# A change to a kernel

A Trainium2 kernel in raw Bass. Each change is traced through the code before it is run; then its result is given, and at the end why.

## The inputs

From the reference program:

~~~python
D_MODEL = 1024
BATCH = 1
SEQ = 512
DEPTH = 1
DEC_BATCH = 8
DEC_SEQ = 1
PAST_LEN = 4096
PAGE_SIZE = 128
N_HEADS_A = 4
DK_A = 128
DV_A = 256
MLSTM_CHUNK = 128
D_B = 1024
N_GROUPS_B = 4
DG_B = D_B // N_GROUPS_B
CHUNK_B = 128
D_FF = 2816
CONV_W = 3
EPS = 1e-6
P_IN = 2 * N_HEADS_A * DK_A + 2 * N_HEADS_A * DV_A + 2 * N_HEADS_A + 2 * D_B + 2 * D_MODEL
kernel_name = "hybrid_mlstm_gmlp_convffn_step"
_drawn_inputs = setup_inputs
def setup_inputs(seed: int = 0) -> dict:
    key = jax.random.key(seed)
    ks = jax.random.split(key, 24)
    nrm = jax.random.normal
    f32 = jnp.float32
    inp = {}
    inp['x_prompt'] = nrm(ks[0], (BATCH, SEQ, D_MODEL), f32)
    inp['x_sample'] = nrm(ks[1], (DEC_BATCH, DEC_SEQ, D_MODEL), f32)
    inp['state_mlstm_C'] = 0.5 * nrm(ks[2], (DEPTH, DEC_BATCH, N_HEADS_A, DV_A, DK_A), f32)
    inp['state_mlstm_n'] = 0.5 * nrm(ks[3], (DEPTH, DEC_BATCH, N_HEADS_A, DK_A), f32)
    inp['state_mlstm_m'] = nrm(ks[4], (DEPTH, DEC_BATCH, N_HEADS_A), f32)
    inp['state_ffn_conv'] = nrm(ks[5], (DEPTH, DEC_BATCH, CONV_W - 1, 2 * D_FF), f32)
    inp['w_in'] = nrm(ks[6], (DEPTH, D_MODEL, P_IN), f32) * D_MODEL ** -0.5
    inp['b_igate'] = -1.0 + 0.1 * nrm(ks[7], (DEPTH, N_HEADS_A), f32)
    inp['b_fgate'] = 3.0 + 0.1 * nrm(ks[8], (DEPTH, N_HEADS_A), f32)
    inp['g_norm1'] = 1.0 + 0.05 * nrm(ks[9], (DEPTH, D_MODEL), f32)
    inp['g_vnorm'] = 1.0 + 0.05 * nrm(ks[10], (DEPTH, D_B), f32)
    inp['w_spatial'] = 0.5 * nrm(ks[11], (DEPTH, N_GROUPS_B, CHUNK_B, CHUNK_B), f32) * CHUNK_B ** -0.5
    inp['b_spatial'] = 1.0 + 0.1 * nrm(ks[12], (DEPTH, N_GROUPS_B, CHUNK_B), f32)
    inp['w_branch_a'] = nrm(ks[13], (DEPTH, N_HEADS_A * DV_A, D_MODEL), f32) * (N_HEADS_A * DV_A) ** -0.5
    inp['w_branch_b'] = nrm(ks[14], (DEPTH, D_B, D_MODEL), f32) * D_B ** -0.5
    inp['w_out'] = nrm(ks[15], (DEPTH, D_MODEL, D_MODEL), f32) * D_MODEL ** -0.5
    inp['g_norm2'] = 1.0 + 0.05 * nrm(ks[16], (DEPTH, D_MODEL), f32)
    inp['w_up'] = nrm(ks[17], (DEPTH, D_MODEL, 2 * D_FF), f32) * D_MODEL ** -0.5
    inp['conv_w'] = nrm(ks[18], (DEPTH, CONV_W, 2 * D_FF), f32) * CONV_W ** -0.5
    inp['conv_b'] = 0.02 * nrm(ks[19], (DEPTH, 2 * D_FF), f32)
    inp['w_down'] = nrm(ks[20], (DEPTH, D_FF, D_MODEL), f32) * D_FF ** -0.5
    inp['g_final'] = 1.0 + 0.05 * nrm(ks[21], (D_MODEL,), f32)
    return inp
def setup_inputs(seed=0):
    import zlib
    import numpy as np
    out = dict(_drawn_inputs(seed))
    spreads = {}
    factors = {'conv_b': 4.364}
    for name, (base, spread) in spreads.items():
        noise = np.random.default_rng([zlib.crc32(name.encode()), seed]).standard_normal(out[name].shape)
        drawn = base * np.exp(spread * noise) if base else spread * noise
        out[name] = __import__('jax').numpy.asarray(drawn.astype(out[name].dtype))
    for name, factor in factors.items():
        out[name] = (out[name] * factor).astype(out[name].dtype)
    return out
~~~

## The kernel

This version passes the check below. Parts that the changes do not touch are left out, as marked.

~~~python
from contextlib import ExitStack
import concourse.bass as bass
from concourse import mybir
F32 = mybir.dt.float32
F32R = mybir.dt.float32r
ALU = mybir.AluOpType
ACT = mybir.ActivationFunctionType
AX_X = mybir.AxisListType.X
P = 128
D_MODEL, SEQ, NB = 1024, 512, 8
NH, DK, DV = 4, 128, 256
NG, D_FF, CONV_W = 4, 2816, 3
# ... lines 13 to 18 stand in the diff
DVA = DV + 1
BIG = -3.0e38
S_GATE = 0
S_VB = S_GATE + 1
S_Q = S_VB + 8
S_U = S_Q + NH
S_K = S_U + 8
S_V = S_K + NH
S_O = S_V + 8
S_BY = S_O + 8
S_AY = S_BY + 16
S_WO = S_AY + 16
S_UP = S_WO + 8
S_DN = S_UP + 2 * FT
DN_CUTS = (0, 8, 15, 22)
N_SLOTS = S_DN + 3 * KT
Y_DVE = 5
B_VB, B_SP, B_K, B_V, B_UNIT = 0, 8, 16, 20, 28
ROWB = 2 * NH * DK
ROW = ROWB + 4 * NH
class At:
    def __init__(self, c, i=None, s=0):
        self.c, self.i, self.s = c, i, s
    def __call__(self, extra=0):
        return self.c + extra if self.i is None else self.i * self.s + (self.c + extra)
    def half(self, extra=0):
        return self.c // 2 + extra if self.i is None else self.i * (self.s // 2) + (self.c // 2 + extra)
    def plus(self, k):
        return At(self.c + k, self.i, self.s)
def hybrid_layer(nc, ins, outs):
    with ExitStack() as ctx:
# ... lines 50 to 53 left out
        def at(name, shape, offset, dt=F32):
            return nc.alloc_sbuf_tensor_at(name, shape, dt, offset=base + offset)
        def sb(name, shape, dt=F32):
            return ctx.enter_context(nc.sbuf_tensor(name, shape, dt))
# ... lines 58 to 76 stand in the diff
        nmx = at("nmx", [NH, NH, SEQ], 5 * XB + 4096)
        d_arg = at("d_arg", [P, SEQ], 5 * XB + 12288)
        d_exp = at("d_exp", [P, SEQ], 5 * XB + 14336)
        srows = at("srows", [NB, ROW], 4 * XB + 8320)
        tq = [at(f"tq{t}", [P, KT, DK], 4 * XB + 8320 + 4160 * t) for t in range(2)]
        n_s = at("n_s", [NB, NH * DK], 4 * XB + 12480)
        n_t = at("n_t", [NB, NH * DK], 4 * XB + 14528)
        hah = at("hah", [P, KT, TOK], 4 * XB, F32R)
        hal = at("hal", [P, KT, TOK], 5 * XB, F32R)
        so = at("so", [P, KT, TOK], 5 * XB)
# ... lines 87 to 91 left out
        up = [at(f"up{t}", [P, 2 + TOK], F0 + 6688 + 2112 * t) for t in range(2)]
        conv = [at(f"conv{t}", [P, TOK], F0 + 10912 + 2080 * t) for t in range(2)]
        silu = at("silu", [P, TOK], F0 + 15072)
        rbc2 = at("rbc2", [P, TOK], F0 + 17152)
# ... lines 96 to 100 left out
        merged = at("merged", [P, KT, TOK], M0)
        x1 = at("x1", [P, KT, TOK], M0)
        Q0 = 7 * XB
        qT = at("qT", [P, NH, TOK], Q0)
# ... lines 105 to 111 left out
        bcum = at("bcum", [NH, SEQ], G0 + 6240)
        mmax = at("mmax", [NH, SEQ], G0 + 8288)
        g3 = at("g3", [P, SEQ], G0 + 10336)
        lfe = at("lfe", [NH, TOK], G0 + 12384)
# ... lines 116 to 121 stand in the diff
        wlo = [at(f"wlo{t}", [P, KT * P], R0 + 16384 + 4096 * t, F32R) for t in range(2)]
# ... lines 123 to 136 left out
        ftmp = [nc.alloc_sbuf_tensor_at(f"ftmp{t}", [P, TOK], F32, offset=ftmp_at + 2080 * t) for t in range(2)]
# ... lines 138 to 185 left out
        nd = sb("nd", [P, 2, 3])
# ... lines 187 to 192 stand in the diff
        s_const = sem("consts_loaded")
# ... lines 194 to 200 left out
        s_xu = sem("x_gain_lo")
        s_r1 = sem("x_scale_ready")
        s_raw = sem("vb_scaled")
# ... lines 204 to 212 left out
        evac = [sem(f"bank_emptied{t}") for t in range(2)]
# ... lines 214 to 232 left out
        s_srow = sem("sample_rows")
# ... lines 234 to 256 left out
        s_m = sem("merged_lo")
# ... lines 258 to 260 left out
        s_x2 = sem("x2_lo")
        s_acc = sem("norm2_sums")
        s_ss2 = sem("norm2_broadcast")
        s_std2 = sem("norm2_std")
        s_ffl = sem("ffn_consts_loaded")
        s_scv = sem("sample_conv_ready")
# ... lines 267 to 272 stand in the diff
        s_al = sem("hidden_lo")
        s_nc = sem("conv_rows_kept")
        s_x2f = sem("result_ready")
# ... lines 276 to 286 left out
        def evacuated(eng, n):
            eng.wait_ge(evac[n.c % 2], n.half(2))
        block = ctx.enter_context(nc.Block())
        @block.sync
        def _(sp):
# ... lines 292 to 338 left out
            for a in range(2):
                h = slice(a * HALF, (a + 1) * HALF)
                for ready_, count, j0, j1 in ((s_y, 2, 0, 2), (s_y, Y_DVE, 2, Y_DVE), (s_yp, KT - Y_DVE, Y_DVE, KT)):
                    sp.wait_ge(ready_, a * (Y_DVE if ready_ is s_y else KT - Y_DVE) + count)
# ... lines 343 to 345 left out
        def _(act):
            def A(out, in_, func=ACT.Copy, **kw_):
                return act.activation(out, in_, func, **kw_)
            def split(n, width=KT * P):
                p = n.c % 2
                act.wait_ge(w_loaded[p], n.half(1) * 16)
                if n.c >= 2:
                    act.wait_ge(done, n())
                A(whi[p][:, 0:width], raw[p][:, 0:width]).then_inc(w_hi, 1)
# ... lines 355 to 357 left out
                act.wait_ge(done, 1)
# ... lines 359 to 367 stand in the diff
            act.dma_start(x0[:, 4:6, :], ins["x_all"][:, 4:6, :]).then_inc(s_x[2], 16)
# ... lines 369 to 372 left out
            for k in range(KT):
# ... lines 374 to 380 left out
                A(xuh[:, k, :], x0[:, k, :], scale=gains[:, 0, k:k + 1]).then_inc(s_xuh, 1)
# ... lines 382 to 384 left out
            A(both(rbc1[:, :]), aux[:, :, 0:HALF], ACT.Sqrt, bias=eps[:, :], scale=1.0 / D_MODEL).then_inc(s_std, 1)
            def normed_hi(k):
                act.wait_ge(s_xr, k + 1)
                A(xh[:, k, :], x0[:, k, :], scale=gains[:, 0, k:k + 1]).then_inc(s_xh, 1)
            def scaled_vb(j):
                act.wait_ge(s_raw, j + 1)
                A(gvs[:, j, :], ftmp[j][:, SEQ:TOK], ACT.Gelu_apprx_tanh)
                act.drain()
                A(ftmp[j][:, :], ftmp[j][:, :], ACT.Gelu_apprx_tanh).then_inc(evac[(S_VB + j) % 2], 1)
# ... lines 394 to 404 left out
            def vb_step(i, t):
                n = At(S_VB + t, i, 2)
                split(n.plus(2))
                apart()
# ... lines 409 to 415 stand in the diff
            A(lfe[:, :], fg[:, :], ACT.Abs, bias=gb[:, 1:2])
            act.drain()
            A(lfe[:, :], lfe[:, :], ACT.Exp, scale=-1.0)
# ... lines 419 to 424 left out
            def q_step(j):
                n = At(S_Q + j)
                if j == 2:
                    act.wait_ge(s_vsr, 1)
# ... lines 429 to 435 stand in the diff
                n = At(S_U + t, i, 2)
                j = i * 2 + t
                split(n.plus(2))
                apart()
                ready(n)
                if first:
                    act.wait_ge(tr_done, B_VB + 7 + t)
# ... lines 443 to 449 stand in the diff
            for t in range(2):
# ... lines 451 to 462 left out
            A(hbh[:, :, SEQ:TOK], us[:, :, :]).then_inc(s_hbh, 1)
            def k_side(h):
                act.wait_ge(s_darg, h + 1)
                A(d_exp[:, :], d_arg[:, :], ACT.Exp).then_inc(s_de, 1)
                for c in range(NC):
                    a = A(wq[:, c * P:(c + 1) * P], aux[:, 1, c * P:(c + 1) * P], ACT.Exp, bias=mpb[:, c, h:h + 1])
                a.then_inc(s_wq, 1)
                A(k_tok[:, :, h, :], trp[h % 2][:, :, :]).then_inc(tre[h % 2], 1)
            for h in range(NH):
# ... lines 472 to 474 left out
                split(n.plus(2))
                ready(n)
                if h < 2:
                    act.wait_ge(s_hbl, 9)
# ... lines 479 to 485 stand in the diff
                act.wait_ge(tr_done, b(1))
                A(v_tok[:, :, i, t * P:(t + 1) * P], trp[t][:, :, :]).then_inc(tre[t], 1)
            def v_step(i, t, first=False):
                n = At(S_V + t, i, 2)
# ... lines 490 to 493 left out
                split(n.plus(2))
                apart()
# ... lines 496 to 502 stand in the diff
            A(srows[:, 0:512], aux[0:NB, 0, :])
# ... lines 504 to 510 left out
            def o_step(i, t):
# ... lines 512 to 516 left out
                for f in range(KT):
                    a = A(kv[:, f, :], rows[t][:, (f // 2) * DK:(f // 2 + 1) * DK], scale=wv[:, b, f:f + 1])
                a.then_inc(s_kv, 1)
# ... lines 520 to 526 stand in the diff
            act.wait_ge(s_p, 1)
            A(hah[:, :, SEQ:TOK], so[:, :, SEQ:TOK]).then_inc(s_hah, 1)
            with act.Fori(0, NC) as c:
                for t in range(4):
# ... lines 531 to 534 left out
                    split(n.plus(2))
                    if t % 2 == 0:
# ... lines 537 to 543 stand in the diff
                        .then_inc(s_hah, 1)
# ... lines 545 to 551 stand in the diff
                A(mh[:, i, :], merged[:, i, :]).then_inc(s_mh, 1)
            with act.Fori(0, KT // 2) as i:
                for t in range(2):
# ... lines 555 to 558 left out
                    A(x2h[:, i * 2 + t, :], x1[:, i * 2 + t, :], scale=gains[:, 2, bass.ds(i * 2 + t, 1)]).then_inc(s_x2h, 1)
            def up_step(i, first=False, last=False):
                for t in range(2):
                    width = (DN_CUTS[t + 1] - DN_CUTS[t]) * P if last else KT * P
                    n = At(S_UP + t, i, 2)
                    if first and t == 0:
                        act.wait_ge(s_ss2, 1)
# ... lines 566 to 578 left out
                A(acth[:, i, :], silu[:, :]).then_inc(s_ah, 1)
# ... lines 580 to 589 left out
            def dn_result(i, t):
                j = i * 2 + t
                apart()
                act.wait_ge(s_x2f, j + 1)
                act.wait_ge(s_accf, j + 1)
                A(sqa[:, :], x1[:, j, :], ACT.Square).then_inc(s_sqf, 1)
# ... lines 596 to 604 left out
            for a in range(2):
                h = slice(a * HALF, (a + 1) * HALF)
                act.wait_ge(s_x2f, KT + a)
                A(sqa[:, h], x1[:, KT - 1, h], ACT.Square).then_inc(s_sqf, 1)
# ... lines 609 to 612 left out
            A(xg[:, KT - 1, :], x1[:, KT - 1, :], scale=gains[:, 3, KT - 1:KT]).then_inc(s_xg, 1)
        @block.vector
        def _(dve):
            TT, TS, STT = dve.tensor_tensor, dve.tensor_scalar, dve.scalar_tensor_tensor
# ... lines 617 to 622 left out
                dve.wait_ge(done, n(2))
# ... lines 624 to 630 stand in the diff
            dve.memset(nd[:, :, :], 0.0).then_inc(evac[1], 1)
# ... lines 632 to 635 left out
            for r in range(KT // 2):
# ... lines 637 to 642 left out
                for k in (2 * r, 2 * r + 1):
                    dve.wait_ge(s_xuh, k + 1)
                    STT(xul[:, k, :], x0[:, k, :], gains[:, 0, k:k + 1], xuh[:, k, :].bitcast(F32),
                        ALU.mult, ALU.subtract).then_inc(s_xu, 1)
            low(At(1))
            dve.wait_ge(s_std, 1)
            dve.reciprocal(rbc1[:, :], rbc1[:, :]).then_inc(s_r1, 1)
# ... lines 650 to 656 stand in the diff
                STT(xl[:, k, :], x0[:, k, :], gains[:, 0, k:k + 1], xh[:, k, :].bitcast(F32),
# ... lines 658 to 664 stand in the diff
            scaled_vb(0)
# ... lines 666 to 691 left out
            def gate_outputs():
# ... lines 693 to 696 left out
                last = mmax[:, :].rearrange("h (c t) -> h c t", c=NC)[:, :, P - 1]
# ... lines 698 to 706 left out
            def vb_side(j):
                dve.wait_ge(tr_done, B_VB + j + 1)
# ... lines 709 to 718 left out
            evacuated(dve, At(S_VB + 7))
# ... lines 720 to 727 stand in the diff
            dve.tensor_copy(rv[:, NC:NC + NB], aux[:, 1, 80:88]).then_inc(s_vsr, 1)
# ... lines 729 to 735 stand in the diff
                cols = bass.ds(i * 2 * P + t * P, P) if not isinstance(i, int) else slice((i * 2 + t) * P, (i * 2 + t + 1) * P)
                for c in range(NC):
                    o = STT(vst[t][:, c, :], g_tok[:, c, cols], rv[:, c:c + 1], gvrow[:, cols], ALU.mult, ALU.mult)
                o.then_inc(s_vst, 1)
            def u_step(i, t, last=False):
# ... lines 741 to 754 left out
                TT(hbl[:, j, 0:SEQ], ftmp[t][:, 0:SEQ], hbh[:, j, 0:SEQ].bitcast(F32), ALU.subtract).then_inc(s_hbl, 1)
# ... lines 756 to 776 left out
            TT(hbl[:, :, SEQ:TOK], us[:, :, :], hbh[:, :, SEQ:TOK].bitcast(F32), ALU.subtract).then_inc(s_hbl, 1)
            def k_side(h):
                dve.wait_ge(tr_done, B_K + h + 1)
                if h == 0:
                    dve.wait_ge(s_gcol, 1)
                for c in range(NC):
                    s = slice(c * P, (c + 1) * P)
                    o = STT(d_arg[:, s], aux[:, 1, s], gcol[:, c, h:h + 1], maskmin[:, :], ALU.add, ALU.min)
                o.then_inc(s_darg, 1)
                dve.wait_ge(s_de, h + 1)
                TT(sd[:, h, :, :].rearrange("p c t -> p (c t)"), aux[:, 0, :], d_exp[:, :], ALU.mult)
                dve.wait_ge(s_wq, h + 1)
                TT(qT[:, h, 0:SEQ], qT[:, h, 0:SEQ], wq[:, :], ALU.mult).then_inc(s_auxu, 1)
            for h in range(NH):
# ... lines 791 to 796 stand in the diff
            TT(R(9), R(1), R(2), ALU.add)
            dve.drain()
            TT(R(3), R(9), R(0), ALU.max)
            dve.drain()
# ... lines 801 to 808 stand in the diff
            TT(n_t[:, :], n_s[:, :], qr, ALU.mult)
            dve.drain()
            dve.tensor_reduce(R(7), h4(n_t[:, :]), AX_X, ALU.add)
            dve.drain()
            TT(n_t[:, :], kr, qr, ALU.mult)
# ... lines 814 to 819 stand in the diff
            TT(R(7), R(7), R(4), ALU.mult)
            dve.drain()
            TT(R(9), R(8), R(7), ALU.add)
# ... lines 823 to 833 left out
            TT(n_s[:, :], n_s[:, :], n_t[:, :], ALU.add)
            dve.tensor_copy(srows[:, 1024:1032].rearrange("p (c h) -> p c h", c=2), srt[:, 4:6, :])
# ... lines 836 to 844 stand in the diff
# ... lines 845 to 868 left out
            TT(so[:, :, SEQ:TOK], so[:, :, SEQ:TOK], hs[:, :, :].rearrange("p b f -> p f b"), ALU.mult).then_inc(s_p, 1)
            dve.wait_ge(s_hah, 1)
            TT(hal[:, :, SEQ:TOK], so[:, :, SEQ:TOK], hah[:, :, SEQ:TOK].bitcast(F32), ALU.subtract).then_inc(s_hal, 1)
            with dve.Fori(0, NC) as c:
                for t in range(4):
# ... lines 874 to 887 left out
                    TT(so[part], so[part], aux[:, 1, 0:DV].rearrange("p (a b) -> p a b", a=2), ALU.mult).then_inc(s_p, 1)
                    if t % 2 == 1:
                        ready(n)
# ... lines 891 to 897 stand in the diff
            with dve.Fori(0, KT) as i:
                n = At(S_AY + 1, i, 2)
# ... lines 900 to 906 stand in the diff
                dve.wait_ge(s_mh, i + 1)
                TT(ml[:, i, :], merged[:, i, :], mh[:, i, :].bitcast(F32), ALU.subtract).then_inc(s_m, 1)
            dve.wait_ge(s_xres, 16)
            with dve.Fori(0, KT // 2) as i:
                for t in range(2):
# ... lines 912 to 918 stand in the diff
                    dve.wait_ge(s_x2h, i * 2 + (t + 1))
                    STT(x2l[:, j, :], x1[:, j, :], gains[:, 2, bass.ds(j, 1)], x2h[:, j, :].bitcast(F32),
                        ALU.mult, ALU.subtract).then_inc(s_x2, 1)
            def hidden_low(i):
                dve.wait_ge(s_ah, i + 1)
                TT(actl[:, i, :], silu[:, :], acth[:, i, :].bitcast(F32), ALU.subtract).then_inc(s_al, 1)
            def up_step(i, first=False, last=False):
                for t in range(2):
                    n = At(S_UP + t, i, 2)
                    f = i * 2 + t
                    if first and t == 0:
# ... lines 930 to 932 left out
                        dve.reciprocal(rbc2[:, :], rbc2[:, :])
                        low(n.plus(2))
                        dve.drain()
# ... lines 936 to 942 stand in the diff
                        hidden_low(i - 1)
                    if not (first and t == 0):
                        low(n.plus(2), (DN_CUTS[t + 1] - DN_CUTS[t]) * P if last else KT * P)
# ... lines 946 to 960 left out
            def dn_tile(i, t, final=False):
                for s in range(1 if final else 3):
                    w = (3 * t + s + 2) % 3
                    low(At(S_DN + 3 * t + s + 2, i, 6), (DN_CUTS[w + 1] - DN_CUTS[w]) * P)
# ... lines 965 to 977 stand in the diff
                TT(acc[:, :], acc[:, :], sqa[:, :], ALU.add).then_inc(s_accf, 1)
# ... lines 979 to 994 left out
        def _(pool):
# ... lines 996 to 1003 left out
            pool.wait_ge(s_xu, KT)
            pool.wait_ge(s_r1, 1)
            for k in range(KT):
                pool.tensor_tensor(x0[:, k, :], x0[:, k, :], rbc1[:, :], ALU.mult).then_inc(s_xr, 1)
# ... lines 1008 to 1015 left out
            def squares(jt, t):
                pool.wait_ge(tre[t], jt.half(2))
# ... lines 1018 to 1033 left out
            pool.tensor_tensor(acct[:, :, :], acct[:, :, :], sqt[:, :, :], ALU.add).then_inc(s_vss, 1)
# ... lines 1035 to 1047 left out
            for b in range(NB):
# ... lines 1049 to 1053 left out
                pair = lambda a: a.rearrange("p (h a) k -> p h a k", h=NH)
                pool.tensor_tensor(pair(tq[b % 2][:, :, :]), pair(c_ring[:, t, :, :]),
                                   rows[t][:, 512:1024].rearrange("p (h k) -> p h k", h=NH).unsqueeze(2)
                                   .broadcast_to([P, NH, 2, DK]), ALU.mult).then_inc(s_tq, 1)
# ... lines 1058 to 1072 left out
            pool.dma_start(xres[:, :, :], ins["x_all"]).then_inc(s_xres, 16)
            pool.wait_ge(s_st, NC * NH + 1)
            pool.dma_start(outs["state"], state[:, :, :]).then_inc(s_out, 16)
            pool.wait_ge(done, S_WO + 1)
# ... lines 1077 to 1086 left out
            pool.tensor_tensor(sconv[:, :, :], sconv[:, :, :], sct[:, :, :], ALU.add).then_inc(s_scv, 1)
# ... lines 1088 to 1095 left out
            pool.nop().then_inc(s_acc, 1)
            with pool.Fori(0, FT) as i:
                for t in range(2):
                    pool.wait_ge(s_up, i * 2 + (t + 1))
                    pool.tensor_copy(nconv[:, i * 2 + t, :], up[t][:, SEQ:2 + TOK]).then_inc(s_nc, 1)
            pool.wait_ge(s_nc, 2 * FT)
# ... lines 1102 to 1111 left out
        @block.tensor
# ... lines 1113 to 1138 stand in the diff
                for c in range(NC):
                    m = pe.transpose(trp[b.c % 2][:, c, :], ftmp[b.c % 2][:, c * P:(c + 1) * P], ident[:, :])
                m.then_inc(tr_done, 1)
            pe.wait_ge(evac[0], 1)
            for k in range(KT):
                pe.wait_ge(s_sq[k % 2], k // 2 + 1)
                for a in range(2):
                    m = MM(aux[:, a, 0:HALF], ones[:, :], sq[k % 2][:, a * HALF:(a + 1) * HALF],
                           start=k == 0, stop=k == KT - 1)
# ... lines 1148 to 1158 stand in the diff
                for t in range(2):
                    vb_tile(i, t)
# ... lines 1161 to 1170 stand in the diff
                pe.wait_ge(tre[t], b.half(1))
                for c in range(NC):
                    m = MM(trp[t][:, c, :], vst[t][:, c, :], ws[:, i, :], start=True, stop=True)
                m.then_inc(tr_done, 1)
            def gate_columns():
# ... lines 1176 to 1178 left out
                MM(aux[:, 1, 0:32], ones[0:NH, :], dm[:, :, :, :].rearrange("k a c h -> k (a c h)"), start=True, stop=True)
                MM(aux[0:NB, 1, 64:68], ig[:, SEQ:TOK], ident[0:NH, 0:NH], start=True, stop=True)
# ... lines 1181 to 1190 stand in the diff
                if h == 0:
                    pe.wait_ge(s_gcol, 1)
                else:
                    pe.wait_ge(s_auxu, h)
                for c in range(NC):
                    s = slice(c * P, (c + 1) * P)
                    MM(aux[:, 0, s], ftmp[h % 2][:, s], qT[:, h, s], start=True, stop=True)
# ... lines 1198 to 1221 stand in the diff
                pe.wait_ge(tre[t % 2], b.half(1))
                pe.wait_ge(s_st, c * 4 + (t + 1))
                num = trp[t % 2][:, :, :].rearrange("p a b -> p (a b)")[:, 0:DVA]
                MM(num, qs[t % 2][:, :], state[:, t, :], start=True, stop=False)
                MM(num, sds[t % 2][:, :], v_tok[:, c, t, :], start=False, stop=True).then_inc(s_num, 1)
                MM(aux[:, 0, 0:DVA], kw[t % 2][:, :], v_tok[:, c, t, :], start=True, stop=True).then_inc(s_unit, 1)
            def unit_transposes(c, t):
                b = At(B_UNIT + t, c, 4)
                pe.wait_ge(tre[t % 2], b.half(2))
                for a in range(2):
                    m = pe.transpose(aux[:, 1, a * P:(a + 1) * P], hn[t % 2][:, a * P:(a + 1) * P], ident[:, :])
                m.then_inc(s_ht, 1)
# ... lines 1234 to 1260 stand in the diff
                    bank = (S_DN + t) % 2
# ... lines 1262 to 1269 stand in the diff
            pe.wait_ge(s_accf, KT)
            for a in range(2):
                MM(aux[:, a, 0:HALF], ones[:, :], acc[:, a * HALF:(a + 1) * HALF], start=True, stop=False)
# ... lines 1273 to 1281 left out
def kernel(**inputs):
# ... lines 1283 to 1290 left out
    q0, k0, v0, o0 = 0, hk, 2 * hk, 2 * hk + hv
# ... lines 1292 to 1333 left out
    back = np.argsort(order)
# ... lines 1335 to 1345 left out
~~~

## The check

Each version is built for the chip and then run in the instruction-level simulator with its race detector on. The run must end, and the outputs must be finite and agree with the reference within bounds. A version can fail by a data race, a semaphore race, a deadlock, NaN or inf, wrong values, a read of memory that it has not written, or a refusal by the build. The simulator fills memory that was never written with NaN and refuses most reads of bytes that still belong to an earlier tile. The race detector takes semaphore waits and drains, with what follows from them, as order. Queue order serves between TensorE's matmuls and transposes, except in the row-tile case below; on another engine it does not order a compute instruction's write after an earlier compute instruction's read, whatever the distance. It also counts as data races, when nothing orders them, two engines on one PSUM bank and 32-partition quadrant, reads included; two matmuls from different row tiles of one tiling mode into one bank and quadrant; and two Pool instructions in which different Q7 cores both read or both write the same 16 partitions, the cores being counted from each operand's start partition. A wait on an engine's compute instruction covers its earlier compute instructions. Most reads of SBUF or PSUM bytes last written under another tensor's name are refused, padding included.

## Change 1, to the kernel above

~~~diff
--- before.py
+++ after.py
@@ -13,6 +13,7 @@
 EPS = 1e-6
 TOK = SEQ + NB
 HALF = TOK // 2
+CUT = 240
 KT = D_MODEL // P
 NC = SEQ // P
 FT = D_FF // P
@@ -58,19 +59,17 @@
         def sem(name):
             return ctx.enter_context(nc.semaphore(name))
         XB = KT * TOK * 4
-        xh = at("xh", [P, KT, TOK], 0, F32R)
-        xl = at("xl", [P, KT, TOK], XB, F32R)
-        x2h = at("x2h", [P, KT, TOK], 0, F32R)
-        x2l = at("x2l", [P, KT, TOK], XB, F32R)
+        def pair(name, offset):
+            t = at(name, [P, 2, KT, TOK], offset, F32R)
+            return t, t[:, 1, :, :], t[:, 0, :, :]
+        x_hl, xh, xl = pair("x_hl", 0)
+        x2_hl, x2h, x2l = pair("x2_hl", 0)
         xg = at("xg", [P, KT, TOK], 0)
         y = at("y", [P, KT, TOK], XB)
-        xuh = at("xuh", [P, KT, TOK], 2 * XB, F32R)
-        xul = at("xul", [P, KT, TOK], 3 * XB, F32R)
+        xu_hl, xuh, xul = pair("xu_hl", 2 * XB)
         rbc1 = at("rbc1", [P, TOK], 5 * XB + 12288)
-        hbh = at("hbh", [P, KT, TOK], 2 * XB, F32R)
-        hbl = at("hbl", [P, KT, TOK], 3 * XB, F32R)
-        mh = at("mh", [P, KT, TOK], 2 * XB, F32R)
-        ml = at("ml", [P, KT, TOK], 3 * XB, F32R)
+        hb_hl, hbh, hbl = pair("hb_hl", 2 * XB)
+        m_hl, mh, ml = pair("m_hl", 2 * XB)
         actl = at("actl", [P, FT, TOK], 2 * XB, F32R)
         g_tok = at("g_tok", [P, NC, D_MODEL], 4 * XB)
         gvrow = at("gvrow", [P, D_MODEL], 5 * XB)
@@ -116,6 +115,7 @@
         assert Q0 + 41152 <= 165952
         xres = at("xres", [P, KT, TOK], Q0)
         acth = at("acth", [P, FT, TOK], Q0, F32R)
+        act_hl = at("act_hl", [P, 2, 5 * XB // 4], 2 * XB, F32R)
         R0 = 165952
         raw = [at(f"raw{t}", [P, KT * P], R0 + 4096 * t) for t in range(2)]
         whi = [at(f"whi{t}", [P, KT * P], R0 + 8192 + 4096 * t, F32R) for t in range(2)]
@@ -187,6 +187,10 @@
         out_ps = [ctx.enter_context(nc.psum_tensor(f"out{t}", [P, 2, 512], F32)) for t in range(2)]
         trp = [ctx.enter_context(nc.psum_tensor(f"trp{t}", [P, NC, P], F32)) for t in range(2)]
         aux = ctx.enter_context(nc.psum_tensor("aux", [P, 2, 512], F32))
+        def tokens(bank):
+            return bank[:, :, :].rearrange("p a b -> p (a b)")[:, 512 - CUT:512 - CUT + TOK]
+        def cross(bank):
+            return bank[:, 0, 512 - 2 * CUT:512 - CUT]
         scratch = nc.dram_tensor("scratch", (NB, ROW), F32).ap()
         s_x = [sem(f"x_loaded{k}") for k in range(KT // 2)]
         s_g = sem("gains_loaded")
@@ -267,6 +271,9 @@
         s_up = sem("up_scaled")
         s_tap = sem("tap2_ready")
         s_cv = sem("conv_ready")
+        s_qc = sem("q_copied")
+        s_kc = sem("k_copied")
+        s_vc = sem("v_copied")
         s_sil = sem("silu_ready")
         s_pr = sem("hidden_product")
         s_ah = sem("hidden_hi")
@@ -359,9 +366,9 @@
             def both(t):
                 return t.rearrange("p (a b) -> p a b", a=2)
             def out2(n):
-                return out_ps[n.c % 2][:, :, 0:HALF]
+                return tokens(out_ps[n.c % 2])
             def smp(n):
-                return out_ps[n.c % 2][:, 1, HALF - NB:HALF]
+                return tokens(out_ps[n.c % 2])[:, SEQ:TOK]
             def table_of_sqrt():
                 A(unused[:, :], eps[:, :], ACT.Sqrt)
             act.dma_start(gains[:, :, :], ins["gains"]).then_inc(s_g, 16)
@@ -409,7 +416,7 @@
                 ready(n)
                 act.wait_ge(tr_done, n(-2))
                 A(gvs[:, i * 2 + t, :], smp(n), ACT.Gelu_apprx_tanh)
-                A(both(ftmp[t][:, :]), out2(n), ACT.Gelu_apprx_tanh).then_inc(evac[n.c % 2], 1)
+                A(ftmp[t][:, :], out2(n), ACT.Gelu_apprx_tanh).then_inc(evac[n.c % 2], 1)
             vb_step(1, 0)
             evacuated(act, At(S_GATE))
             act.wait_ge(s_const, 16)
@@ -429,7 +436,7 @@
                     A(rv[:, :], rv[:, :], ACT.Sqrt, bias=eps[:, :], scale=1.0 / D_MODEL).then_inc(s_rv, 1)
                 split(n.plus(2))
                 ready(n)
-                A(both(qT[:, j, :]), out2(n)).then_inc(evac[n.c % 2], 1)
+                A(qT[:, j, :], out2(n)).then_inc(s_qc, 1)
             for j in range(NH):
                 q_step(j)
             def u_step(i, t, first=False):
@@ -443,7 +450,7 @@
                 else:
                     act.wait_ge(s_hbl, i * 2 + (t - 1))
                 A(us[:, j, :], smp(n), ACT.Gelu_apprx_tanh)
-                A(both(ftmp[t][:, :]), out2(n), ACT.Gelu_apprx_tanh).then_inc(evac[n.c % 2], 1)
+                A(ftmp[t][:, :], out2(n), ACT.Gelu_apprx_tanh).then_inc(evac[n.c % 2], 1)
                 apart()
                 act.wait_ge(s_hbp, i * 2 + (t + 1))
                 A(hbh[:, j, 0:SEQ], ftmp[t][:, 0:SEQ]).then_inc(s_hbh, 1)
@@ -479,7 +486,7 @@
                 else:
                     act.wait_ge(tr_done, B_K + h - 1)
                 A(ks[:, h, :], smp(n), scale=DK ** -0.5)
-                A(both(ftmp[h % 2][:, :]), out2(n), scale=DK ** -0.5).then_inc(evac[n.c % 2], 1)
+                A(ftmp[h % 2][:, :], out2(n), scale=DK ** -0.5).then_inc(s_kc, 1)
             def v_side(i, t):
                 b = At(B_V + t, i, 2)
                 apart()
@@ -496,7 +503,7 @@
                 ready(n)
                 act.wait_ge(tr_done, At(B_V + t, i, 2)(-1))
                 A(vs[:, :, i * 2 + t], smp(n))
-                A(both(ftmp[t][:, :]), out2(n)).then_inc(evac[n.c % 2], 1)
+                A(ftmp[t][:, :], out2(n)).then_inc(s_vc, 1)
             for t in range(2):
                 v_step(0, t, True)
             act.wait_ge(s_rowd, 1)
@@ -520,7 +527,7 @@
                 split(n.plus(2))
                 apart()
                 ready(n)
-                A(both(so[:, b, :]), out2(n), ACT.Sigmoid).then_inc(evac[n.c % 2], 1)
+                A(so[:, b, :], out2(n), ACT.Sigmoid).then_inc(evac[n.c % 2], 1)
             with act.Fori(0, 2) as i:
                 for t in range(4):
                     o_step(i, t)
@@ -537,7 +544,7 @@
                         ready(n)
                         if t == 0:
                             act.wait_ge(s_hal, 1)
-                        A(both(ftmp[t // 2][:, :]), out2(n), ACT.Sigmoid).then_inc(evac[n.c % 2], 1)
+                        A(ftmp[t // 2][:, :], out2(n), ACT.Sigmoid).then_inc(evac[n.c % 2], 1)
                     apart()
                     act.wait_ge(s_p, c * 4 + (t + 2))
                     A(hah[:, 2 * t:2 * t + 2, bass.ds(c * P, P)], so[:, 2 * t:2 * t + 2, bass.ds(c * P, P)])\
@@ -545,7 +552,7 @@
             with act.Fori(0, KT) as i:
                 n = At(S_AY, i, 2)
                 split(n.plus(2))
-                A(both(ftmp[0][:, :]), out2(n), ACT.Sigmoid).then_inc(evac[n.c % 2], 1)
+                A(ftmp[0][:, :], out2(n), ACT.Sigmoid).then_inc(evac[n.c % 2], 1)
                 split(n.plus(3))
                 apart()
                 act.wait_ge(s_ms, i + 1)
@@ -624,7 +631,7 @@
             def both(t):
                 return t.rearrange("p (a b) -> p a b", a=2)
             def out2(n):
-                return out_ps[n.c % 2][:, :, 0:HALF]
+                return tokens(out_ps[n.c % 2])
             dve.memset(eps[:, :], EPS)
             dve.memset(mrun[:, :], 0.0).then_inc(s_init, 1)
             dve.memset(ones[:, :], 1.0).then_inc(evac[0], 1)
@@ -650,7 +657,7 @@
             dve.drain()
             ready(At(S_GATE))
             for at0, rows_ in ((0, ig), (32, fg)):
-                o = TT(both(rows_[:, :]), out_ps[0][at0:at0 + NH, :, 0:HALF], both(rbc1[at0:at0 + NH, :]), ALU.mult)
+                o = TT(rows_[:, :], tokens(out_ps[0])[at0:at0 + NH, :], rbc1[at0:at0 + NH, :], ALU.mult)
             o.then_inc(evac[0], 1)
             def normed_low(k):
                 dve.wait_ge(s_xh, k + 1)
@@ -658,7 +665,7 @@
                     ALU.mult, ALU.subtract).then_inc(s_xn, 1)
             def scaled_vb(j):
                 ready(At(S_VB + j))
-                TT(both(ftmp[j][:, :]), out2(At(S_VB + j)), both(rbc1[:, :]), ALU.mult).then_inc(s_raw, 1)
+                TT(ftmp[j][:, :], out2(At(S_VB + j)), rbc1[:, :], ALU.mult).then_inc(s_raw, 1)
             low(At(2))
             for k in range(4):
                 normed_low(k)
@@ -720,8 +727,13 @@
             TT(ssq[:, :, :], gvs[:, :, :], gvs[:, :, :], ALU.mult)
             dve.drain()
             dve.tensor_reduce(cq[:, :], ssq[:, :, :].rearrange("p f b -> p b f"), AX_X, ALU.add).then_inc(s_ssm, 1)
+            def q_cross(j):
+                dve.wait_ge(s_qc, j + 1)
+                TT(qT[:, j, 0:CUT], cross(out_ps[(S_Q + j) % 2]), qT[:, j, 0:CUT], ALU.add).then_inc(evac[(S_Q + j) % 2], 1)
             low(At(S_Q + 2))
+            q_cross(0)
             low(At(S_Q + 3))
+            q_cross(1)
             dve.wait_ge(s_vss, 1)
             dve.tensor_reduce(rv[:, 0:NC], acct[:, :, :], AX_X, ALU.add)
             dve.wait_ge(s_ssk, 8)
@@ -729,7 +741,9 @@
             dve.wait_ge(s_rv, 1)
             dve.reciprocal(rv[:, :], rv[:, :])
             low(At(S_Q + 4))
+            q_cross(2)
             low(At(S_Q + 5))
+            q_cross(3)
             dve.wait_ge(s_cp, 48)
             dve.drain()
             def v_stage(i, t):
@@ -791,6 +805,9 @@
                 if h >= 1:
                     k_side(h - 1)
                 low(At(S_K + h + 2))
+                dve.wait_ge(s_kc, h + 1)
+                front = ftmp[h % 2][:, 0:CUT]
+                STT(front, cross(out_ps[(S_K + h) % 2]), DK ** -0.5, front, ALU.mult, ALU.add).then_inc(evac[(S_K + h) % 2], 1)
             k_side(NH - 1)
             R = lambda r: srt[:, r, :]
             dve.wait_ge(s_ss, 32)
@@ -801,8 +818,14 @@
             TT(R(4), R(9), R(3), ALU.subtract)
             TT(R(5), R(0), R(3), ALU.subtract)
             TS(R(6), R(3), -1.0, None, ALU.mult).then_inc(s_sg, 1)
+            def v_cross(i, t):
+                front = ftmp[t][:, 0:CUT]
+                dve.wait_ge(s_vc, i * 2 + (t + 1))
+                TT(front, cross(out_ps[(S_V + t) % 2]), front, ALU.add).then_inc(evac[(S_V + t) % 2], 1)
             low(At(S_V + 2))
+            v_cross(0, 0)
             low(At(S_V + 3))
+            v_cross(0, 1)
             dve.wait_ge(s_srow, 1)
             h4 = lambda a: a.rearrange("p (h k) -> p h k", h=NH)
             kr, qr = srows[:, 0:512], srows[:, 512:1024]
@@ -814,6 +837,7 @@
             dve.drain()
             dve.tensor_reduce(R(8), h4(n_t[:, :]), AX_X, ALU.add)
             low(At(S_V + 4))
+            v_cross(1, 0)
             dve.wait_ge(s_sge, 1)
             dve.drain()
             TT(R(8), R(8), R(5), ALU.mult)
@@ -836,9 +860,11 @@
             TT(srows[:, 1032:1036], R(4), R(11), ALU.mult)
             TT(srows[:, 1036:1040], R(8), R(11), ALU.mult).then_inc(s_srd, 1)
             low(At(S_V + 5))
+            v_cross(1, 1)
             with dve.Fori(2, 4) as i:
                 for t in range(2):
                     low(At(S_V + t + 2, i, 2))
+                    v_cross(i, t)
             evacuated(dve, At(S_V + 7))
             evacuated(dve, At(S_V + 6))
             dve.wait_ge(s_scal, 16)
@@ -891,7 +917,7 @@
                         evacuated(dve, n.plus(-1))
                         for r in range(4):
                             dve.wait_ge(s_cs[r], 32)
-                        TT(both(merged[:, c * 2 + t // 2, :]), both(ftmp[t // 2][:, :]), out2(n), ALU.mult)\
+                        TT(merged[:, c * 2 + t // 2, :], ftmp[t // 2][:, :], out2(n), ALU.mult)\
                             .then_inc(evac[n.c % 2], 1)
                     dve.wait_ge(s_hah, c * 4 + (t + 2))
                     TT(hal[part], so[part], hah[part].bitcast(F32), ALU.subtract).then_inc(s_hal, 1)
@@ -900,7 +926,7 @@
                 low(n.plus(1))
                 ready(n)
                 evacuated(dve, n.plus(-1))
-                TT(both(ftmp[0][:, :]), both(ftmp[0][:, :]), out2(n), ALU.mult).then_inc(evac[n.c % 2], 1)
+                TT(ftmp[0][:, :], ftmp[0][:, :], out2(n), ALU.mult).then_inc(evac[n.c % 2], 1)
                 low(n.plus(2))
                 dve.drain()
                 TT(merged[:, i, :], merged[:, i, :], ftmp[0][:, :], ALU.add).then_inc(s_ms, 1)
@@ -912,7 +938,9 @@
                     n = At(S_WO + t, i, 2)
                     j = i * 2 + t
                     ready(n)
-                    TT(both(x1[:, j, :]), out2(n), both(xres[:, j, :]), ALU.add).then_inc(evac[n.c % 2], 1)
+                    TT(x1[:, j, :], out2(n), xres[:, j, :], ALU.add)
+                    dve.drain()
+                    TT(x1[:, j, 0:CUT], cross(out_ps[n.c % 2]), x1[:, j, 0:CUT], ALU.add).then_inc(evac[n.c % 2], 1)
                     dve.drain()
                     dve.nop().then_inc(s_x1, 1)
                     low(n.plus(2))
@@ -936,7 +964,7 @@
                     ready(n)
                     if not first:
                         dve.wait_ge(s_nc, i * 2 + (t - 1))
-                    TT(both(up[t][:, 2:2 + TOK]), out2(n), both(rbc2[:, :]), ALU.mult).then_inc(evac[n.c % 2], 1)
+                    TT(up[t][:, 2:2 + TOK], out2(n), rbc2[:, :], ALU.mult).then_inc(evac[n.c % 2], 1)
                     dve.drain()
                     dve.nop().then_inc(s_up, 1)
                     if t == 0 and not first:
@@ -965,13 +993,19 @@
                 j = i * 2 + t
                 dve.wait_ge(done, At(S_DN + 3 * t + 2, i, 6)(2))
                 bank = (S_DN + t) % 2
-                o = out_ps[bank][:, :, 0:HALF]
+                o = tokens(out_ps[bank])
                 if final:
                     for a in range(2):
                         h = slice(a * HALF, (a + 1) * HALF)
-                        TT(x1[:, j, h], o[:, a, :], x1[:, j, h], ALU.add).then_inc(s_x2f, 1)
+                        m = TT(x1[:, j, h], o[:, h], x1[:, j, h], ALU.add)
+                        if a == 0:
+                            dve.drain()
+                            m = TT(x1[:, j, 0:CUT], cross(out_ps[bank]), x1[:, j, 0:CUT], ALU.add)
+                        m.then_inc(s_x2f, 1)
                     return
-                TT(both(x1[:, j, :]), o, both(x1[:, j, :]), ALU.add).then_inc(evac[bank], 1)
+                TT(x1[:, j, :], o, x1[:, j, :], ALU.add)
+                dve.drain()
+                TT(x1[:, j, 0:CUT], cross(out_ps[bank]), x1[:, j, 0:CUT], ALU.add).then_inc(evac[bank], 1)
                 dve.drain()
                 dve.nop().then_inc(s_x2f, 1)
                 dve.wait_ge(s_sqf, j + 1)
@@ -1113,26 +1147,41 @@
         def _(pe):
             def MM(*a, **k):
                 return pe.matmul(*a, **k)
-            def tile(n, hi, lo, k0=0, nk=KT, bank=None, use=None, start=True, stop=True, mid=None, mid_at=3, each=None, end=None):
+            def tile(n, hl, k0=0, nk=KT, bank=None, use=None, start=True, stop=True, mid=None, mid_at=3, each=None, end=None,
+                     twin=False):
                 p = n.c % 2
                 pe.wait_ge(w_lo, n(1))
                 if start:
                     pe.wait_ge(evac[p if bank is None else bank], n.half(1) if use is None else use)
-                o = out_ps[p if bank is None else bank]
+                b = out_ps[p if bank is None else bank]
+                both_ = b[:, 0, 512 - 2 * CUT:512].rearrange("p (a t) -> p a t", a=2)
+                front, back = b[:, 0, 512 - CUT:512], b[:, 1, 0:TOK - CUT]
                 for k in range(nk):
                     if each is not None:
                         pe.wait_ge(each, k + 1)
                     w = slice(k * P, (k + 1) * P)
-                    for wt, x in ((whi[p], hi), (whi[p], lo), (wlo[p], hi)):
-                        for a in range(2):
-                            m = MM(o[:, a, 0:HALF], wt[:, w], x[:, k0 + k, a * HALF:(a + 1) * HALF],
-                                   start=start and k == 0 and wt is whi[p] and x is hi,
-                                   stop=stop and k == nk - 1 and wt is wlo[p])
+                    first, last = start and k == 0, stop and k == nk - 1
+                    x, hi, lo = hl(k0 + k)
+                    if twin:
+                        MM(both_, whi[p][:, w], x[:, :, 0:CUT], start=first, stop=last, skip_group_check=True)
+                    else:
+                        MM(front, whi[p][:, w], hi[:, 0:CUT], start=first, stop=False)
+                        MM(front, whi[p][:, w], lo[:, 0:CUT], start=False, stop=False)
+                    MM(back, whi[p][:, w], hi[:, CUT:TOK], start=first, stop=False)
+                    MM(back, whi[p][:, w], lo[:, CUT:TOK], start=False, stop=False)
+                    MM(front, wlo[p][:, w], hi[:, 0:CUT], start=False, stop=last, skip_group_check=twin)
+                    m = MM(back, wlo[p][:, w], hi[:, CUT:TOK], start=False, stop=last)
                     if k == mid_at and mid is not None:
                         mid()
                 m.then_inc(done, 1)
                 if end is not None:
                     end()
+            def of(t):
+                return lambda k: (t[:, :, k, :], t[:, 1, k, :], t[:, 0, k, :])
+            def ha_of(k):
+                return None, hah[:, k, :], hal[:, k, :]
+            def act_of(k):
+                return act_hl[:, :, k * TOK:(k + 1) * TOK], acth[:, k, :], actl[:, k, :]
             def transposes(b, evn):
                 evacuated(pe, evn)
                 pe.wait_ge(tre[b.c % 2], b.half(1))
@@ -1148,11 +1197,11 @@
                 m.then_inc(s_ssk if k < KT - 1 else done, 1)
             def vb_tile(i, t, each=None):
                 n = At(S_VB + t, i, 2)
-                tile(n, xh, xl, each=each, mid_at=5, mid=lambda: transposes(At(B_VB + t - 1, i, 2), n.plus(-1)))
-            tile(At(S_GATE), xuh, xul, each=s_xu)
-            tile(At(S_VB), xuh, xul)
+                tile(n, of(x_hl), each=each, mid_at=5, mid=lambda: transposes(At(B_VB + t - 1, i, 2), n.plus(-1)))
+            tile(At(S_GATE), of(xu_hl), each=s_xu)
+            tile(At(S_VB), of(xu_hl))
             pe.wait_ge(s_tri, 1)
-            tile(At(S_VB + 1), xuh, xul, end=lambda: transposes(At(B_VB), At(S_VB)))
+            tile(At(S_VB + 1), of(xu_hl), end=lambda: transposes(At(B_VB), At(S_VB)))
             vb_tile(1, 0, each=s_xn)
             vb_tile(1, 1)
             with pe.Fori(2, 4) as i:
@@ -1161,10 +1210,10 @@
             def v_sums():
                 pe.wait_ge(s_ssm, 1)
                 MM(aux[:, 1, 80:88], ones[:, :], cq[:, :], start=True, stop=True).then_inc(s_ssk, 1)
-            tile(At(S_Q), xh, xl, mid_at=5, mid=lambda: transposes(At(B_VB + 7), At(S_VB + 7)))
-            tile(At(S_Q + 1), xh, xl, mid=v_sums)
+            tile(At(S_Q), of(x_hl), twin=True, mid_at=5, mid=lambda: transposes(At(B_VB + 7), At(S_VB + 7)))
+            tile(At(S_Q + 1), of(x_hl), twin=True, mid=v_sums)
             for j in range(2, NH):
-                tile(At(S_Q + j), xh, xl)
+                tile(At(S_Q + j), of(x_hl), twin=True)
             def spatial(i, t):
                 b = At(B_SP + t, i, 2)
                 pe.wait_ge(s_vst, i * 2 + (t + 1))
@@ -1181,10 +1230,10 @@
                 MM(aux[0:NB, 1, 68:72], lf[:, SEQ:TOK], ident[0:NH, 0:NH], start=True, stop=True).then_inc(s_gcd, 1)
             pe.wait_ge(s_tri, 2)
             for t in range(2):
-                tile(At(S_U + t), xh, xl, end=lambda: spatial(0, t))
+                tile(At(S_U + t), of(x_hl), end=lambda: spatial(0, t))
             with pe.Fori(1, 4) as i:
                 for t in range(2):
-                    tile(At(S_U + t, i, 2), xh, xl, end=lambda: spatial(i, t))
+                    tile(At(S_U + t, i, 2), of(x_hl), end=lambda: spatial(i, t))
             gate_columns()
             def k_side(h):
                 evacuated(pe, At(S_K + h))
@@ -1198,24 +1247,24 @@
                 MM(aux[:, 1, :], ones[0:NH, :], nmx[:, h, :], start=True, stop=True)
                 transposes(At(B_K + h), At(S_K + h))
             for h in range(NH):
-                tile(At(S_K + h), xh, xl, mid=(lambda: k_side(h - 1)) if h >= 1 else None)
+                tile(At(S_K + h), of(x_hl), twin=True, mid_at=5, mid=(lambda: k_side(h - 1)) if h >= 1 else None)
             def sample_rows():
                 pe.wait_ge(s_auxu, NH)
                 for h in range(NH):
                     pe.transpose(aux[0:NB, 0, h * P:(h + 1) * P], ks[:, h, :], ident[:, :])
                     m = pe.transpose(aux[0:NB, 1, h * P:(h + 1) * P], qT[:, h, SEQ:TOK], ident[:, :])
                 m.then_inc(s_rowd, 1)
-            tile(At(S_V), xh, xl, mid=lambda: k_side(NH - 1))
-            tile(At(S_V + 1), xh, xl, mid=lambda: transposes(At(B_V), At(S_V)), end=sample_rows)
+            tile(At(S_V), of(x_hl), twin=True, mid_at=5, mid=lambda: k_side(NH - 1))
+            tile(At(S_V + 1), of(x_hl), twin=True, mid_at=5, mid=lambda: transposes(At(B_V), At(S_V)), end=sample_rows)
             with pe.Fori(1, 4) as i:
                 for t in range(2):
-                    tile(At(S_V + t, i, 2), xh, xl,
+                    tile(At(S_V + t, i, 2), of(x_hl), twin=True, mid_at=5,
                          mid=lambda: transposes(At(B_V + t - 1, i, 2), At(S_V + t - 1, i, 2)))
-            tile(At(S_O), xh, xl, mid=lambda: transposes(At(B_V + 7), At(S_V + 7)))
-            tile(At(S_O + 1), xh, xl)
+            tile(At(S_O), of(x_hl), mid=lambda: transposes(At(B_V + 7), At(S_V + 7)))
+            tile(At(S_O + 1), of(x_hl))
             with pe.Fori(1, 4) as i:
                 for t in range(2):
-                    tile(At(S_O + t, i, 2), xh, xl)
+                    tile(At(S_O + t, i, 2), of(x_hl))
             def unit_products(c, t):
                 b = At(B_UNIT + t, c, 4)
                 pe.wait_ge(s_stg, c * 4 + (t + 1))
@@ -1234,27 +1283,27 @@
             pe.wait_ge(s_hbl, 9)
             with pe.Fori(0, NC) as c:
                 for t in range(4):
-                    xs = (xh, xl) if t % 2 == 0 else (hbh, hbl)
-                    tile(At(S_BY + t, c, 4), *xs, mid_at=1, mid=lambda: unit_products(c, t), end=lambda: unit_transposes(c, t))
+                    xs = of(x_hl) if t % 2 == 0 else of(hb_hl)
+                    tile(At(S_BY + t, c, 4), xs, mid_at=1, mid=lambda: unit_products(c, t), end=lambda: unit_transposes(c, t))
             with pe.Fori(0, KT) as i:
-                tile(At(S_AY, i, 2), xh, xl)
+                tile(At(S_AY, i, 2), of(x_hl))
                 pe.wait_ge(s_hal, NC * NH + 1)
-                tile(At(S_AY + 1, i, 2), hah, hal)
-            tile(At(S_WO), mh, ml, each=s_m)
-            tile(At(S_WO + 1), mh, ml)
+                tile(At(S_AY + 1, i, 2), ha_of)
+            tile(At(S_WO), of(m_hl), twin=True, each=s_m)
+            tile(At(S_WO + 1), of(m_hl), twin=True)
             with pe.Fori(1, 4) as i:
                 for t in range(2):
-                    tile(At(S_WO + t, i, 2), mh, ml)
+                    tile(At(S_WO + t, i, 2), of(m_hl), twin=True)
             def norm_sums(ready, count, signal):
                 pe.wait_ge(ready, count)
                 for a in range(2):
                     m = MM(aux[:, a, 0:HALF], ones[:, :], acc[:, a * HALF:(a + 1) * HALF], start=True, stop=True)
                 m.then_inc(signal, 1)
-            tile(At(S_UP), x2h, x2l, each=s_x2, mid_at=5, mid=lambda: norm_sums(s_acc, 1, s_ss2))
-            tile(At(S_UP + 1), x2h, x2l)
+            tile(At(S_UP), of(x2_hl), each=s_x2, mid_at=5, mid=lambda: norm_sums(s_acc, 1, s_ss2))
+            tile(At(S_UP + 1), of(x2_hl))
             with pe.Fori(1, FT) as i:
                 for t in range(2):
-                    tile(At(S_UP + t, i, 2), x2h, x2l)
+                    tile(At(S_UP + t, i, 2), of(x2_hl))
             def dn_pair(i, first=False):
                 for s in range(6):
                     t, q = s // 3, s % 3
@@ -1262,8 +1311,8 @@
                     n = At(S_DN + s, i, 6)
                     if first and s < 3:
                         pe.wait_ge(s_al, FT - 1 if q < 2 else FT)
-                    tile(n, acth, actl, k0=DN_CUTS[q], nk=DN_CUTS[q + 1] - DN_CUTS[q], bank=bank,
-                         use=At(S_DN + t, i, 2).half(1), start=q == 0, stop=q == 2)
+                    tile(n, act_of, k0=DN_CUTS[q], nk=DN_CUTS[q + 1] - DN_CUTS[q], bank=bank,
+                         use=At(S_DN + t, i, 2).half(1), start=q == 0, stop=q == 2, twin=True)
             dn_pair(0, True)
             with pe.Fori(1, KT // 2) as i:
                 dn_pair(i)
~~~

### Trace

1. The diff, in order.
- Adds `CUT = 240`.
- xh/xl, x2h/x2l, xuh/xul, hbh/hbl and mh/ml become views of the pair tensors x_hl, x2_hl, xu_hl, hb_hl and m_hl.
- Adds `act_hl` at 2·XB. `actl` and `acth` stay.
- Adds the PSUM views `tokens` and `cross`, and the semaphores s_qc, s_kc, s_vc.
- ScalarE: `out2` and `smp` use `tokens`. The Q, K and V copies signal the new semaphores in place of evac.
- VectorE: `out2` uses `tokens`. q_cross, a K cross-add, v_cross and cross-adds into x1 for WO and DN are added.
- TensorE: `tile` takes an `hl` function and `twin`. The Q, K, V, WO and DN tiles are twin. Several `mid_at` become 5.

2. PSUM columns. Flat `tokens` is 272 to 791. `front` is bank 0, 272..511 (240 columns), and `back` is bank 1, 0..279 (280 columns), so 240+280 = 520 = TOK. `both_` is bank 0, 32..511, as 2×240: a=0 is 32..271, which is `cross`, and a=1 is 272..511, which is `front`. The pair order is index 0 = low, 1 = high, so whi·lo lands in `cross` and whi·hi in `front`. The moving count is 480, inside one bank. Each output stays in one 2 KiB bank. `smp` gives flat 784..791, the last eight tokens.

3. Do the start flags lose a partial sum? The Trainium skill (PSUM) says a first matmul clears the bits of its whole bank. With twin, `MM(both_, ..., start=first)` is the only starter in bank 0 and `back` the only one in bank 1; `front` with wlo has start=False, finds its bits set, and adds. Without twin, each bank again has one starter. For DN, start holds only at q == 0, k == 0, so segments 8, 7 and 7 accumulate into both halves. The late `front` product after a stop carries `skip_group_check=twin`. The sums are right.

4. Are the Q tiles ordered? ScalarE writes qT[:, j, :] and raises s_qc to j+1; `q_cross` waits for j+1, reads `cross`, adds in place and raises evac. Tile S_Q+j+2 waits for that evac, so neither reader meets TensorE in the bank. Could there be a cycle at j == 2, where ScalarE waits for s_vsr? VectorE raises s_vsr after q_cross(1), which needs only q_step(1), already issued. v_sums comes in the middle of S_Q+1, which needs nothing from q_cross. For j=3, q_cross(3) follows `low(At(S_Q + 5))`, and then `dve.drain()` closes. No cycle.

5. The K tiles. h=0: low(S_K+2), wait for s_kc 1, STT on ftmp[0][0:240], evac. h=1: VectorE runs k_side(0) first, needing tr_done B_K+1, given in the middle of tile S_K+1; TensorE's k_side(0) begins with `evacuated(pe, At(S_K + h))`, met by the STT of h=0. h=2 and h=3 are the same, one and two steps on. ftmp[h % 2] is rewritten by ScalarE at h+2 after `act.wait_ge(tr_done, B_K + h - 1)`, that is, after the transposes of h, which follow the evac. The scale DK^-0.5 is applied to `cross` and was already applied to `front`. The STT has one PSUM tensor input, which is legal.

6. The V tiles. v_cross(0,0) waits for s_vc 1 after low(S_V+2), (0,1) for 2, (1,0) for 3, (1,1) for 4, and the loop i = 2..3 takes 5 to 8. Tile S_V+2 needs v_cross(0,0), which VectorE reaches before its wait on s_srow; tile S_V+4 needs v_cross(1,0), which stands before the wait on s_sge. The transposes wait for evac, so they read summed ftmp. The ScalarE lines around s_sge are left out, but no printed line makes a v_step wait for what comes after v_cross.

7. WO and DN results. `TT(x1..., out2(n), xres...)`, `dve.drain()`, then the cross add to columns 0..239 with evac: read after write and write after write are both covered by the drain. In the last DN tile, a=0 adds 0..259, drains, adds cross to 0..239, and only then signals; a=1 adds 260..519. The count of s_x2f is still two.

8. Who writes the new pair operands, under which name? x_hl: `xh` and `xl` are slices of the one allocation, so ScalarE's and VectorE's writes carry the name x_hl, and TensorE reads x_hl. The same holds for x2_hl, xu_hl, hb_hl and m_hl. For S_WO, `each=s_m` waits for ml[k], which itself follows mh[k] through s_mh. These close.

9. Who writes act_hl? XB = 8·520·4 = 16640 bytes. act_hl has two halves of 20800 elements, 83200 bytes = 5·XB each: half 0 begins at 2·XB = 33280 and half 1 at 7·XB = 116480 = Q0. `actl` is at 2·XB and `acth` at Q0, so for k = 0 the element addresses coincide: k·TOK in each half. At k = 21 the slice ends at 22·520 = 11440 < 20800. Address and values are right. The declared range runs to 199680 across the weight ring, but nothing touches act_hl there.

10. But the name? `actl = at("actl", ...)` and `acth = at("acth", ...)` remain separate allocations. The writers are `A(acth[:, i, :], silu[:, :])` and `TT(actl[:, i, :], silu[:, :], ...)`. No printed line writes act_hl. The reader is `act_of`, returning `act_hl[:, :, k * TOK:(k + 1) * TOK]`, used in `MM(both_, whi[p][:, w], x[:, :, 0:CUT], ...)` because dn_pair passes `twin=True`. At dn_pair(0, True), s=0, k=0, the instruction reads columns 0..239 of actl[:, 0] and acth[:, 0], both last written as actl and acth. The check refuses most reads of bytes last written under another tensor's name.

11. Could a left-out line write act_hl? The name is introduced by this diff, and every added line is printed; none writes it. So the first DN product is refused on every schedule. The front and back products through `hi` and `lo` use acth and actl and would be accepted.

12. Ordering at that read is sound: `pe.wait_ge(s_al, FT - 1 if q < 2 else FT)` covers both writes for the tiles of segments 0 and 1, so no race precedes it. The other regions of the diff close in steps 2 to 8. The single fault is the DN twin operand read through act_hl, met at tile S_DN. The forecast is a refused read of bytes belonging to another tensor.

Verdict before the run: it reads memory that it has not written, or goes out of bounds (chance of passing: 7 in 100).

### Result

The version read memory that it had not written, or went out of bounds.

~~~text
RuntimeError: Attempt to read data for sbuf tensor act_hl_99 (id: 57) accessed memory that's potentially conflicting with
  - actl_57 (line 56, 
~~~

## Trying a fix

Steps 9 to 11 found this fault: act_hl_99 (id 57) is the DN twin operand, and actl_57, allocated at line 56, wrote its low half. The message is cut there. The repair makes actl and acth views of act_hl, so writers and reader share one name.

~~~diff
--- before.py
+++ after.py
@@ -71,5 +71,4 @@
         hb_hl, hbh, hbl = pair("hb_hl", 2 * XB)
         m_hl, mh, ml = pair("m_hl", 2 * XB)
-        actl = at("actl", [P, FT, TOK], 2 * XB, F32R)
         g_tok = at("g_tok", [P, NC, D_MODEL], 4 * XB)
         gvrow = at("gvrow", [P, D_MODEL], 5 * XB)
@@ -115,6 +114,6 @@
         assert Q0 + 41152 <= 165952
         xres = at("xres", [P, KT, TOK], Q0)
-        acth = at("acth", [P, FT, TOK], Q0, F32R)
         act_hl = at("act_hl", [P, 2, 5 * XB // 4], 2 * XB, F32R)
+        actl, acth = [act_hl[:, a, 0:FT * TOK].rearrange("p (k t) -> p k t", k=FT) for a in range(2)]
         R0 = 165952
         raw = [at(f"raw{t}", [P, KT * P], R0 + 4096 * t) for t in range(2)]
~~~

Both halves are now written and read as act_hl, at unchanged addresses 2·XB and 7·XB = Q0, with unchanged waits. The new risk is the wide gap between the halves, which holds other tensors' bytes. The printed read of so[:, 2 * t:2 * t + 2, ...] already skips bytes written as hal, so gaps should not count. The DN cross-adds, not reached before, could hide a second fault, but their drains and counts look complete. Chance of passing: 82 in 100.

The patched version passed the check.

The pass confirms that naming the hidden halves through one tensor satisfies the check, and that the DN tiles and cross-adds behind the refused read are accepted. The patch quiets the check: addresses, instructions and waits stay as they were, and it gives up no part of the change. The two hunks were tested only together, and the patched version was not run on a chip. No other printed twin operand needs the same mend.

## Why change 1 failed

The rule is the check's own: most reads of bytes last written under another tensor's name are refused, this one among them. Before the change, each product of a DN tile read one half under its writer's name.

The patch moves no data. On a chip (not run) the failing version would read the intended bytes: `s_al` orders the writes, the offsets match, and the reads end by 162240, below 165952.

The trace in hindsight. The forecast was right, and step 10 decided it; step 9 supplied the matching offsets, which recount to 33280 and 116480. Step 6 rested partly on left-out ScalarE lines around s_sge. The patched version keeps the PSUM column split, the cross-adds and the new semaphores, so the closings of steps 2 to 8 agree with its pass.

To carry over. When a change reads existing bytes through another tensor, check that the last write to each byte read was made through that same tensor or a view of it; equal byte offsets do not satisfy a check that goes by tensor name.
